# A change to a kernel

A Trainium2 kernel in raw Bass. Each change is traced through the code before it is run; then its result is given, and at the end why.

## The inputs

From the reference program:

~~~python
D_MODEL = 1024
BATCH = 1
SEQ = 256
DEPTH = 1
HEAD_DIM = 64
NSA_HEADS = 8
NSA_KV_GROUPS = 2
NSA_HPG = NSA_HEADS // NSA_KV_GROUPS
NSA_WIDTH = NSA_HEADS * HEAD_DIM
NSA_KV_COLS = NSA_KV_GROUPS * HEAD_DIM
FOX_HEADS = 8
FOX_WIDTH = FOX_HEADS * HEAD_DIM
CMP_BLOCK = 32
CMP_STRIDE = 16
CMP_HIDDEN = 256
SEL_BLOCK = 64
SEL_TOPN = 16
SEL_Q_BLOCK = 32
WINDOW = 512
Q_BLOCK = 128
N_EXPERTS = 32
TOP_K = 4
D_FF = D_MODEL
SWIGLU_LIMIT = 7.0
SWIGLU_ALPHA = 1.702
RMS_EPS = 1e-6
NEG_INF = -1e30
FORCED_SCORE = 1e9
S1 = NSA_WIDTH
S2 = S1 + 6 * NSA_KV_COLS
S3 = S2 + 3 * NSA_HEADS
S4 = S3 + 3 * FOX_WIDTH
S5 = S4 + FOX_HEADS
D_IN = S5 + 2 * D_MODEL
kernel_name = 'hybrid_nsa_fox_moe_block'
~~~

The reference program's inputs, by name, type and shape:

~~~text
x: float32 [1, 256, 1024]
g_attn: float32 [1, 1024]
w_in: float32 [1, 1024, 4896]
qn_nsa: float32 [1, 64]
kn_cmp: float32 [1, 64]
kn_sel: float32 [1, 64]
kn_win: float32 [1, 64]
pos_cmp_k: float32 [1, 32, 64]
w_ck1: float32 [1, 2048, 256]
b_ck1: float32 [1, 256]
w_ck2: float32 [1, 256, 64]
b_ck2: float32 [1, 64]
pos_cmp_v: float32 [1, 32, 64]
w_cv1: float32 [1, 2048, 256]
b_cv1: float32 [1, 256]
w_cv2: float32 [1, 256, 64]
b_cv2: float32 [1, 64]
b_nsa_gate: float32 [1, 24]
qn_fox: float32 [1, 64]
kn_fox: float32 [1, 64]
b_forget: float32 [1, 8]
w_up_nsa: float32 [1, 512, 1024]
w_up_fox: float32 [1, 512, 1024]
b_merge: float32 [1, 2048]
w_out: float32 [1, 1024, 1024]
g_mlp: float32 [1, 1024]
w_router: float32 [1, 1024, 32]
b_router: float32 [1, 32]
w_e_gate: float32 [1, 32, 1024, 1024]
b_e_gate: float32 [1, 32, 1024]
w_e_up: float32 [1, 32, 1024, 1024]
b_e_up: float32 [1, 32, 1024]
w_e_down: float32 [1, 32, 1024, 1024]
b_e_down: float32 [1, 32, 1024]
~~~

## The kernel

This version passes the check below. Parts that the changes do not touch are left out, as marked.

~~~python
from contextlib import ExitStack
import concourse.bass as bass
from concourse import mybir
ALU = mybir.AluOpType
ACT = mybir.ActivationFunctionType
F32 = mybir.dt.float32
I32 = mybir.dt.int32
AX = mybir.AxisListType
P = 128
T = 256
NT = T // P
D = 1024
KD = D // P
DH = 64
DE = DH + 1
HN = 8
G = 2
HF = 8
NC = 16
CMP_BLOCK, CMP_STRIDE = 32, 16
E = 32
C = 64
ROUNDS = T // C
TOPK = 4
# ... lines 25 to 33 left out
R_GA, R_GM, R_PK, R_PV, R_BK1, R_BV1, R_BM = 0, 8, 16, 32, 48, 50, 52
R_QN, R_KC, R_KS, R_KW, R_QF, R_KF, R_ALL = 68, 69, 70, 71, 72, 73, 74
B_GATE, B_CK2, B_CV2, B_ROUTER, B_ALL = 0, 32, 96, 160, 192
def build(nc, a, out):
    with ExitStack() as ctx:
        def sb(name, shape, dt=F32):
            return ctx.enter_context(nc.sbuf_tensor(name, shape, dt))
        def sem(name):
            return ctx.enter_context(nc.semaphore(name))
        banks = [ctx.enter_context(nc.psum_tensor(f"bank{i}", [P, 512], F32)) for i in range(4)]
        bank45 = ctx.enter_context(nc.psum_tensor("bank45", [P, 2, 512], F32))
        bank67 = ctx.enter_context(nc.psum_tensor("bank67", [P, 2, 512], F32))
        PJ = [banks[0], banks[1]]
        S = [banks[2], banks[3]]
        TB = [bank45[:, 0, :], bank45[:, 1, :]]
        OB = [bank67[:, 0, :], bank67[:, 1, :]]
        ring = sb("ring", [P, SLOTS, 4096])
        x = sb("x", [P, NT, D])
        xn = sb("xn", [P, NT, D])
        hT = sb("hT", [P, KD, T])
        rows = sb("rows", [P, 4096])
        heads = sb("heads", [P, 7168])
        late = sb("late", [P, 4096])
        work = sb("work", [P, 2304])
        vrow = sb("vrow", [R_ALL, P])
        vcol = sb("vcol", [P, R_ALL])
        scaled = sb("scaled", [P, 18])
        brow = sb("brow", [1, B_ALL])
        w_c2 = sb("w_c2", [P, 2, 2, DH])
        w_r = sb("w_r", [P, KD, E])
        ident = sb("ident", [P, P])
        causal = sb("causal", [P, T])
        before = sb("before", [P, P])
        upto = sb("upto", [P, P])
        ones = sb("ones", [P, P])
# ... lines 69 to 71 left out
        cneg = sb("cneg", [P, NT, NC])
        slot_no = sb("slot_no", [P, C])
# ... lines 74 to 79 stand in the diff
        o = 0
        q_tok = tok(o, HN); o += NT * HN * DE
# ... lines 82 to 89 left out
        vs = xflat[:, 0:256].rearrange("p (t g d) -> p t g d", t=NT, g=G)
        vw = xflat[:, 256:512].rearrange("p (t g d) -> p t g d", t=NT, g=G)
# ... lines 92 to 98 stand in the diff
            return heads[0:DE, off:off + n * T].rearrange("p (h t) -> p h t", t=T)
        qT, ksT, kwT = feat(0, HN), feat(2048, G), feat(2560, G)
# ... lines 101 to 107 left out
        b_down = heads[0:E, 6144:7168]
# ... lines 109 to 119 left out
        ss = sm_(2); rr = sm_(2); minus_half = sm_(8)
# ... lines 121 to 128 left out
        lg = sm_(64, "p (t e) -> p t e", t=NT); top8 = sm_(16, "p (t e) -> p t e", t=NT)
        above = sm_(64, "p (t e) -> p t e", t=NT)
        tot = sm_(8)
# ... lines 132 to 143 left out
        equal = work[:, 256:320].rearrange("p (t e) -> p t e", t=NT)
        count = work[:, 320:384].rearrange("p (t e) -> p t e", t=NT)
        chosen = work[:, 384:448].rearrange("p (t e) -> p t e", t=NT)
        comb = work[:, 448:512].rearrange("p (t e) -> p t e", t=NT)
        hot = work[:, 512:640].rearrange("p (t s) -> p t s", t=NT)
        hotw = work[:, 640:896].rearrange("p (t u s) -> p t u s", t=NT, u=2)
        hotT = work[:, 896:1152].rearrange("p (t q) -> p t q", t=NT)
# ... lines 151 to 158 stand in the diff
        v_step, a_step, v_loop_step = sem("vector_step"), sem("scalar_step"), sem("vector_loop_step")
        vec_turned, vec_kept = sem("vec_turned"), sem("vec_kept")
        xn_made, xn_turned, hT_made = sem("xn_made"), sem("xn_turned"), sem("hT_made")
        proj_done, proj_read_a, proj_read_v = sem("proj_done"), sem("proj_read_a"), sem("proj_read_v")
        gates_kept, gates_tanh, f_abs, f_exp, f_ln, f_neg = map(sem, (
            "gates_kept", "gates_tanh", "f_abs", "f_exp", "f_ln", "f_neg"))
        f_summed, f_placed = sem("f_summed"), sem("f_placed")
        kv_turned, blk_made, hid_done, hid_in, hid_tanh, hid_made = map(sem, (
            "kv_turned", "blk_made", "hid_done", "hid_in", "hid_tanh", "hid_made"))
        ck_done, ck_kept, ck_turned, ck_ready = map(sem, ("ck_done", "ck_kept", "ck_turned", "ck_ready"))
        turned, kept_a, kept_v = sem("turned"), sem("kept_a"), sem("kept_v")
        cs_done, cs_max, cs_exp, cp_made, cp_turned, cpT_made, co_done, co_kept = map(sem, (
            "cs_done", "cs_max", "cs_exp", "cp_made", "cp_turned", "cpT_made", "co_done", "co_kept"))
        s_done, s_max, p_made, p_turned, pT_made, o_done, o_kept = map(sem, (
            "s_done", "s_max", "p_made", "p_turned", "pT_made", "o_done", "o_kept"))
# ... lines 174 to 179 stand in the diff
        hotw_made, hotw_turned, hotT_made = sem("hotw_made"), sem("hotw_turned"), sem("hotT_made")
        half_done = {m: sem(f"expert_{m}_half_done") for m in ("gate", "up", "down")}
        mat_done = {m: sem(f"expert_{m}_done") for m in ("gate", "up", "down")}
        g_made, sig_made, up_read, eh_made, eh_turned, ehT_made = map(sem, (
            "g_made", "sig_made", "up_read", "eh_made", "eh_turned", "ehT_made"))
        y_kept, spread_done, added, rows_added = map(sem, (
# ... lines 186 to 219 left out
            arrives[name] = (s, n_in[s])
        freed = {"kv": (proj_done, 2), "kw": (proj_done, 4), "q": (proj_done, 6), "ck1": (hid_done, 1),
# ... lines 222 to 228 stand in the diff
        ex_half = {"gate": (0, 1), "up": (2, 3), "down": (4, 5)}
        ex_src = {"gate": "w_e_gate", "up": "w_e_up", "down": "w_e_down"}
        def col(ap, n):
# ... lines 232 to 238 stand in the diff
                for src, c0, w in pieces:
                    sp.dma_start(view[name][:, :, c0:c0 + w], src).then_inc(ring_in[slot_of[name]], 16)
            def expert_loads(e, free):
                for m in ("gate", "up", "down"):
                    src = a[ex_src[m]][0, bass.ds(e, 1)] if not isinstance(e, int) else a[ex_src[m]][0, e:e + 1]
# ... lines 244 to 250 stand in the diff
            last = [b[0] for b in BLOCKS[-SLOTS:]]
            expert_loads(0, lambda m, h: freed[last[ex_half[m][h]]])
            with sp.Fori(1, E) as it:
                expert_loads(it, lambda m, h: ((half_done if h == 0 else mat_done)[m], it))
            sp.wait_ge(route_made, 1)
# ... lines 256 to 259 left out
            sp.wait_ge(rows_added, total)
            sp.dma_start(out[0].rearrange("(t p) n -> p t n", p=P), x[:, :, :]).then_inc(out_sent, 16)
            sp.wait_ge(out_sent, 16)
        @block.gpsimd
        def _(pool):
            n = [0]
            def step(ins):
                n[0] += 1
                ins.then_inc(pool_step, 1)
                pool.wait_ge(pool_step, n[0])
            nc.gpsimd.memset(vrow[:, :], 1.0).then_inc(vrow_set, 1)
            step(nc.gpsimd.memset(minus_half, -0.5))
            step(nc.gpsimd.memset(ident[:, :], 0.0))
            nc.gpsimd.affine_select(out=ident[:, :], in_=ident[:, :], compare_op=ALU.not_equal, fill=1.0,
                                    base=0, pattern=[[-1, P]], channel_multiplier=1).then_inc(consts_made, 1)
            step(nc.gpsimd.memset(ones[:, :], 1.0))
            nc.gpsimd.affine_select(out=upto[:, :], in_=ones[:, :], compare_op=ALU.is_ge, fill=0.0,
                                    base=0, pattern=[[1, P]], channel_multiplier=-1)
            nc.gpsimd.affine_select(out=before[:, :], in_=ones[:, :], compare_op=ALU.is_gt, fill=0.0,
                                    base=0, pattern=[[1, P]], channel_multiplier=-1)
            step(nc.gpsimd.memset(causal[:, :], 0.0))
            nc.gpsimd.affine_select(out=causal[:, :], in_=causal[:, :], compare_op=ALU.is_ge, fill=NEG,
                                    base=P, pattern=[[-1, T]], channel_multiplier=1)
            nc.gpsimd.iota(t_pos[:, :], pattern=[[P, NT]], base=0, channel_multiplier=1,
# ... lines 284 to 289 stand in the diff
            nc.gpsimd.tensor_scalar(cneg[:, :, :], cmask[:, :, :], -1.0, -NEG, ALU.add, ALU.mult)
            step(nc.gpsimd.memset(spread[:, :], 0.0))
            nc.gpsimd.affine_select(out=spread[:, :].rearrange("p (h c) -> p h c", h=HN),
                                    in_=spread[:, :].rearrange("p (h c) -> p h c", h=HN),
                                    compare_op=ALU.not_equal, fill=1.0, base=0,
                                    pattern=[[0, HN], [-1, NC]], channel_multiplier=1)
            step(nc.gpsimd.memset(own_head[:, :], 1.0))
            step(nc.gpsimd.affine_select(out=own_head[:, :], in_=own_head[:, :], compare_op=ALU.is_ge, fill=0.0,
                                         base=0, pattern=[[-NC, HN]], channel_multiplier=1))
            nc.gpsimd.affine_select(out=own_head[:, :], in_=own_head[:, :], compare_op=ALU.is_ge, fill=0.0,
                                    base=NC - 1, pattern=[[NC, HN]], channel_multiplier=-1)
# ... lines 301 to 305 left out
            for g in range(G):
                nc.gpsimd.iota(ck65[:, g, DH:DE], pattern=[[0, 1]], base=CMP_BLOCK - 1, channel_multiplier=CMP_STRIDE,
                               allow_small_or_imprecise_dtypes=True)
            for g in range(G):
                nc.gpsimd.iota(ks_tok[:, :, g, DH:DE], pattern=[[P, NT], [0, 1]], base=0, channel_multiplier=1,
                               allow_small_or_imprecise_dtypes=True)
# ... lines 312 to 318 stand in the diff
        def _(act):
            n = [0]
            def step(ins):
# ... lines 322 to 342 stand in the diff
                b, t, ps = i // 2, i % 2, PJ[i % 2]
                act.wait_ge(proj_done, i + 1)
                dve_before = i if i < 10 else 10
                if i >= 2 and b < 5:
# ... lines 347 to 353 stand in the diff
                    nc.scalar.activation(vs[:, t], kv[:, 3], ACT.Copy)
                    nc.scalar.activation(sq[i % 2][:, 0:P], ps[:, 256:384], ACT.Square).then_inc(proj_read_a, 1)
                elif b == 1:
                    nc.scalar.activation(vw[:, t], ps[:, 128:256].rearrange("p (g d) -> p g d", g=G), ACT.Copy)
                    nc.scalar.activation(gates[:, t], ps[:, 256:288], ACT.Copy).then_inc(gates_kept, 1)
                    nc.scalar.activation(sq[i % 2][:, 0:P], ps[:, 0:128], ACT.Square).then_inc(proj_read_a, 1)
                    if t == 1:
# ... lines 361 to 364 left out
                        nc.scalar.activation(fb[:, :, :], fa[:, :, :], ACT.Exp, scale=-1.0).then_inc(f_exp, 1)
# ... lines 366 to 369 left out
                else:
                    nc.scalar.activation(sq[i % 2], ps[:, :], ACT.Square).then_inc(proj_read_a, 1)
# ... lines 372 to 374 left out
            for u in range(0, len(UNITS), 2):
# ... lines 376 to 379 left out
                if u == 4:
                    act.wait_ge(cs_max, 1)
                    nc.scalar.activation(cp, cp, ACT.Exp).then_inc(cs_exp, 1)
            for m in range(24):
# ... lines 384 to 386 left out
                nc.scalar.activation(pr[m % 2][:, 0:P], sm[m % 2][:, 0:P], ACT.Exp, bias=nmx[:, m % 2, 0:1],
                                     accum_out=sums[:, m, 0:1])
                nc.scalar.activation(pr[m % 2][:, P:384], sm[m % 2][:, P:384], ACT.Exp, bias=nmx[:, m % 2, 1:2],
                                     accum_out=sums[:, m, 1:2]).then_inc(p_made, 1)
# ... lines 391 to 394 left out
            act.wait_ge(o_done, 3)
            act.dma_start(b_down, a["b_e_down"][0]).then_inc(bdown_in, 16)
# ... lines 397 to 404 stand in the diff
            def expert(it, first):
                if not first:
                    keep_y(it)
                act.wait_ge(g_made, it + 1)
# ... lines 409 to 417 stand in the diff
        @block.vector
        def _(dve):
            n = [0]
            def step(ins):
                n[0] += 1
                ins.then_inc(v_step, 1)
                dve.wait_ge(v_step, n[0])
            n_inv = [0]
            def inv_rms(dst, src, width):
# ... lines 427 to 452 stand in the diff
                step(nc.vector.tensor_reduce(ssq[:, 0:n_heads], sq[i % 2][:, 0:n_heads * DH].rearrange("p (h d) -> p h d", d=DH),
                                             AX.X, ALU.add))
                inv_rms(rrq[:, 0:n_heads], ssq[:, 0:n_heads], DH)
                nc.vector.tensor_tensor(dst, ps[:, c0:c0 + n_heads * DH].rearrange("p (h d) -> p h d", d=DH),
                                        col(rrq[:, 0:n_heads], DH), ALU.mult).then_inc(proj_read_v, 1)
# ... lines 458 to 467 left out
            nc.vector.tensor_tensor(fb[:, :, :], fa[:, :, :], gates[:, :, 24:32], ALU.subtract).then_inc(f_neg, 1)
# ... lines 469 to 500 left out
            nc.vector.scalar_tensor_tensor(out=hflat, in0=hid_b, scalar=1.0, in1=hid_a, op0=ALU.add, op1=ALU.mult).then_inc(hid_made, 1)
# ... lines 502 to 508 left out
            nc.vector.tensor_copy(vc16, S[1][0:NC, P:2 * P]).then_inc(ck_kept, 1)
            dve.wait_ge(f_summed, 1)
            nc.vector.tensor_copy(fk_tok[:, :, :, DH], OB[0][:, 0:16].rearrange("p (t h) -> p t h", t=NT)).then_inc(f_placed, 1)
# ... lines 512 to 547 left out
            nc.vector.tensor_tensor(c3, c3, col(csum, NC), ALU.mult).then_inc(cp_made, 1)
# ... lines 549 to 551 left out
            nc.vector.tensor_copy(cpT, S[1][:, 0:T].rearrange("p (t q) -> p t q", t=NT)).then_inc(cpT_made, 1)
            dve.wait_ge(co_done, 1)
            nc.vector.tensor_copy(o_nsa[:, 0, :], OB[0])
            nc.vector.tensor_copy(o_nsa[:, 1, :], OB[1]).then_inc(co_kept, 1)
# ... lines 556 to 565 left out
            def keep_pT(m):
                dve.wait_ge(p_turned, m + 1)
                nc.vector.tensor_copy(prT[m % 2], TB[m % 2][:, 0:384]).then_inc(pT_made, 1)
# ... lines 569 to 592 left out
            for mix in range(2):
                for t2 in range(2):
                    dve.wait_ge(o_turned, 2 * mix + t2 + 1)
                    nc.vector.tensor_copy(oT[mix][:, 2 * t2:2 * t2 + 2, :],
                                          (S, TB)[mix][t2][:, :].rearrange("p (k t) -> p k t", k=2)).then_inc(oT_made, 1)
            dve.wait_ge(merge_made, 16)
            for c in range(KD):
                dve.wait_ge(up_done, c + 1)
                ps = PJ[c % 2]
                step(nc.vector.scalar_tensor_tensor(out=yT[:, c, :], in0=mergeT[:, c, :], scalar=1.0, in1=ps[:, 0:T],
                                                    op0=ALU.add, op1=ALU.mult))
                step(nc.vector.scalar_tensor_tensor(out=tmp_up, in0=mergeT[:, KD + c, :], scalar=1.0, in1=ps[:, T:2 * T],
# ... lines 605 to 639 stand in the diff
                                                      in1=chosen[:, t, :], op0=ALU.add, op1=ALU.mult)
# ... lines 641 to 652 stand in the diff
                step(nc.vector.scalar_tensor_tensor(out=tot[:, 1:2], in0=tot[:, 0:1], scalar=float(C * r), in1=tot[:, 1:2],
                                                    op0=ALU.is_gt, op1=ALU.add))
# ... lines 655 to 668 stand in the diff
                    k[0] += 1
                    ins.then_inc(v_loop_step, 1)
                    dve.wait_ge(v_loop_step, it * CHAIN + k[0])
                e = it if isinstance(it, int) else it & (E - 1)
                rv = route[:, :].rearrange("p (s j) -> p s j", j=4)
                rcols = rv[:, it:it + 2, :] if isinstance(it, int) else rv[:, bass.ds(it, 2), :]
                chain(nc.vector.tensor_copy(now.rearrange("p (s j) -> p s j", j=4), rcols))
                dve.wait_ge(gathered, it + 1)
                for t in range(NT):
                    last = nc.vector.tensor_scalar(hot[:, t, :], slot_no[:, :], now[:, 4 + t:5 + t], None, ALU.is_equal)
                last.then_inc(hot_made, 1)
                if not first:
                    dve.wait_ge(hotw_turned, it)
                for t in range(NT):
# ... lines 683 to 689 stand in the diff
                dve.wait_ge(mat_done["up"], it + 1)
                nc.vector.tensor_scalar(e_u, banks[2][:, :], LIMIT, -LIMIT, ALU.min, ALU.max).then_inc(up_read, 1)
                dve.wait_ge(up_read, it + 1)
                dve.wait_ge(g_made, it + 1)
                chain(nc.vector.scalar_tensor_tensor(out=e_u, in0=e_u, scalar=1.0, in1=e_g, op0=ALU.add, op1=ALU.mult))
                dve.wait_ge(sig_made, it + 1)
                nc.vector.tensor_tensor(e_h, e_u, e_sig, ALU.mult).then_inc(eh_made, 1)
                next_sel(it, chain)
                dve.wait_ge(eh_turned, it + 1)
                nc.vector.tensor_copy(e_hT, bank45[:, 0, :].rearrange("p (k h s) -> p k h s", h=2, s=C)).then_inc(ehT_made, 1)
                keep_x(it + 1)
                assert k[0] == CHAIN
            def next_sel(it, chain):
                e1 = (it + 1) & (E - 1)
                col_e = ident[0:E, e1:e1 + 1] if isinstance(e1, int) else ident[0:E, bass.ds(e1, 1)]
                chain(nc.vector.tensor_copy(e_sel, col_e.to_broadcast([E, C])))
# ... lines 706 to 711 stand in the diff
                    dve.wait_ge(spread_done, i * 4 + j + 1)
                    ins = nc.vector.tensor_tensor(x[:, t, 512 * h:512 * h + 512], x[:, t, 512 * h:512 * h + 512],
                                                  bank67[:, j % 2, :], ALU.add)
                    if j != 2:
# ... lines 716 to 725 stand in the diff
                expert(it, False)
            add_rows(dve.value_load(total_i[0:1, 1:2], min_val=E - 1, max_val=ROUNDS * E - 1))
# ... lines 728 to 748 stand in the diff
                    pe.wait_ge(proj_read_a, i - 1)
                    pe.wait_ge(proj_read_v, min(i - 1, 10))
                wait_block(pe, name)
                w = view[name]
# ... lines 753 to 758 stand in the diff
            project(1, "kv", 512)
            project(2, "kw", 288)
# ... lines 761 to 793 left out
            mm(OB[0][:, 8:16], upto[:, :], fb[:, 1, :], start=False, stop=True).then_inc(f_summed, 1)
# ... lines 795 to 799 left out
            mm(S[1][:, 0:P], spread[:, :], vc16, start=True, stop=True).then_inc(ck_turned, 1)
# ... lines 801 to 836 left out
            def scores(m):
# ... lines 838 to 841 left out
                mm(S[m % 2][:, P:384], q[:, h, P:T], k[:, g, :], start=True, stop=True).then_inc(s_done, 1)
# ... lines 843 to 897 left out
            for c in range(KD):
                if c >= 2:
                    pe.wait_ge(y_made, c - 1)
                for mix, name in enumerate(("up_nsa", "up_fox")):
                    wait_block(pe, name)
                    for k in range(4):
# ... lines 904 to 943 stand in the diff
                    for t in range(NT):
                        last = mm(banks[0][:, C * k:C * k + C], xn[:, t, P * k:P * k + P], hot[:, t, :], start=(t == 0), stop=(t == NT - 1))
                last.then_inc(gathered, 1)
            def product(m, bank, lhs, it, halves=(0, 1)):
                biased = m != "down"
                for h in halves:
# ... lines 950 to 956 left out
                    for k in range(4):
                        kk = 4 * h + k
# ... lines 959 to 962 left out
            def scatter(i):
                pe.wait_ge(y_kept, i + 1)
                pe.wait_ge(hotT_made, i + 1)
                for j in range(4):
# ... lines 967 to 969 left out
                    mm(bank67[:, j % 2, :], hotT[C * h:C * h + C, t, :], e_y[C * h:C * h + C, :], start=True, stop=True).then_inc(spread_done, 1)
            def x_of(kk):
                return e_x[:, kk, :]
            def h_of(kk):
                return e_hT[:, kk % 4, kk // 4, :]
# ... lines 975 to 981 stand in the diff
                gather(it + 1)
                pe.wait_ge(hotw_made, it + 1)
                for t in range(NT):
                    last = nc.tensor.transpose(bank45[:, 1, P * t:P * t + P], hotw[:, t, :, :].rearrange("p u s -> p (u s)"), ident[:, :])
                last.then_inc(hotw_turned, 1)
                pe.wait_ge(eh_made, it + 1)
                for k in range(4):
                    last = nc.tensor.transpose(bank45[:, 0, P * k:P * k + P], e_h[:, P * k:P * k + P], ident[:, :])
# ... lines 990 to 1002 stand in the diff
_INS = ['x', 'g_attn', 'w_in', 'qn_nsa', 'kn_cmp', 'kn_sel', 'kn_win', 'pos_cmp_k', 'w_ck1', 'b_ck1', 'w_ck2', 'b_ck2',
# ... lines 1004 to 1021 left out
~~~

## The check

Each version is built for the chip and then run in the instruction-level simulator with its race detector on. The run must end, and the outputs must be finite and agree with the reference within bounds. A version can fail by a data race, a semaphore race, a deadlock, NaN or inf, wrong values, a read of memory that it has not written, or a refusal by the build. The simulator fills memory that was never written with NaN and refuses most reads of bytes that still belong to an earlier tile.

## Change 1, to the kernel above

~~~diff
--- before.py
+++ after.py
@@ -74,6 +74,8 @@
         t_pos = sb("t_pos", [P, NT])
         small = sb("small", [P, 640])
         route = sb("route", [P, (ROUNDS * E + 2) * 4])
+        in_tile = sb("in_tile", [P, NT * E])
+        round_off = sb("round_off", [P, ROUNDS])
         total_i = sb("total_i", [1, 2], I32)
         def tok(off, n):
             return rows[:, off:off + NT * n * DE].rearrange("p (t h d) -> p t h d", t=NT, h=n)
@@ -92,7 +94,7 @@
         fv = xflat[:, 512:1536].rearrange("p (t h d) -> p t h d", t=NT, h=HF)
         kc_dup = xflat[:, 1536:2048].rearrange("p (t g u d) -> p t g u d", t=NT, g=G, u=2)
         vc_dup = late[:, 2048:2560].rearrange("p (t g u d) -> p t g u d", t=NT, g=G, u=2)
-        e_rows = late[0:E, 0:2048].rearrange("p (m n) -> p m n", m=2)
+        e_rows = late[0:E, 2048:4096].rearrange("p (m n) -> p m n", m=2)
         v_block = late[:, 2560:3072].rearrange("p (h d) -> p h d", h=HN)
         mergeT = late[:, :].rearrange("p (c t) -> p c t", t=T)
         def feat(off, n):
@@ -151,8 +153,9 @@
         combT = work[0:E, 1152:1408].rearrange("p (t q) -> p t q", t=NT)
         e_sel = work[0:E, 1408:1472]
         rv0 = route[:, 0:4]
-        x_in, vec_in, small_in, ebias_in, bdown_in, out_sent = map(sem, (
-            "x_in", "vec_in", "small_in", "ebias_in", "bdown_in", "out_sent"))
+        x_in = [sem(f"x_in{t}") for t in range(NT)]
+        vec_in, small_in, ebias_in, bdown_in, out_sent = map(sem, (
+            "vec_in", "small_in", "ebias_in", "bdown_in", "out_sent"))
         ring_in = [sem(f"ring_in{i}") for i in range(SLOTS)]
         vrow_set, pool_step, consts_made = map(sem, ("vrow_set", "pool_step", "consts_made"))
         mean_made, inv_made = sem("mean_made"), sem("inv_made")
@@ -174,6 +177,7 @@
         merge_done, merge_made = sem("merge_done"), sem("merge_made")
         o_turned, oT_made, up_done, y_made, out_done, x1_made = map(sem, (
             "o_turned", "oT_made", "up_done", "y_made", "out_done", "x1_made"))
+        squared, summed, lg_moved, lg_exp, comb_made = map(sem, ("squared", "summed", "lg_moved", "lg_exp", "comb_made"))
         lg_done, sel_made, pos_done, route_made, comb_turned, combT_made, bd_done, bd_added = map(sem, (
             "lg_done", "sel_made", "pos_done", "route_made", "comb_turned", "combT_made", "bd_done", "bd_added"))
         hot_made, gathered, ex_made = sem("hot_made"), sem("gathered"), sem("ex_made")
@@ -222,7 +226,7 @@
                  "cv1": (hid_done, 2), "fk": (proj_done, 8), "fq": (proj_done, 10), "fv": (proj_done, 12)}
         for i in range(4):
             freed[f"merge{i}"] = (merge_done, 4 * i + 4)
-        freed |= {"up_nsa": (up_done, KD), "up_fox": (up_done, KD), "out0": (out_done, 1), "out1": (out_done, 2)}
+        freed |= {"up_nsa": (up_done, KD), "up_fox": (up_done, KD), "out0": (out_done, 2), "out1": (out_done, 4)}
         def wait_block(eng, name):
             s, v = arrives[name]
             eng.wait_ge(ring_in[s], v)
@@ -232,7 +236,17 @@
             return ap.unsqueeze(2).to_broadcast([ap.shape[0], ap.shape[1], n])
         @block.sync
         def _(sp):
-            sp.dma_start(x[:, :, :], a["x"][0].rearrange("(t p) n -> p t n", p=P)).then_inc(x_in, 16)
+            for t in range(NT):
+                sp.dma_start(x[:, t, :], a["x"][0, P * t:P * t + P, :]).then_inc(x_in[t], 16)
+            sp.wait_ge(vrow_set, 1)
+            for r0, nr, name in ((R_GA, 8, "g_attn"), (R_GM, 8, "g_mlp"), (R_BK1, 2, "b_ck1"), (R_BV1, 2, "b_cv1"),
+                                 (R_BM, 16, "b_merge")):
+                sp.dma_start(vrow[r0:r0 + nr, :], a[name][0].rearrange("(r n) -> r n", r=nr)).then_inc(vec_in, 16)
+            for r0, name in ((R_QN, "qn_nsa"), (R_KC, "kn_cmp"), (R_KS, "kn_sel"), (R_KW, "kn_win"),
+                             (R_QF, "qn_fox"), (R_KF, "kn_fox")):
+                sp.dma_start(vrow[r0:r0 + 1, 0:DH], a[name]).then_inc(vec_in, 16)
+            for r0, name in ((R_PK, "pos_cmp_k"), (R_PV, "pos_cmp_v")):
+                sp.dma_start(vrow[r0:r0 + 16, :], a[name][0].rearrange("(r u) d -> r (u d)", u=2)).then_inc(vec_in, 16)
             for i, (name, pieces, k, n) in enumerate(BLOCKS):
                 if i >= SLOTS:
                     sp.wait_ge(*freed[BLOCKS[i - SLOTS][0]])
@@ -244,7 +258,7 @@
                     src = src.rearrange("o (k p) n -> p (o k) n", p=P)
                     for h in range(2):
                         s = ex_half[m][h]
-                        sp.wait_ge(x_in, 16)
+                        sp.wait_ge(vrow_set, 1)
                         sp.wait_ge(*free(m, h))
                         sp.dma_start(ring[:, s, :].rearrange("p (k n) -> p k n", k=4),
                                      src[:, 4 * h:4 * h + 4, :]).then_inc(ring_in[s], 16)
@@ -284,6 +298,11 @@
                            allow_small_or_imprecise_dtypes=True)
             nc.gpsimd.iota(slot_no[:, :], pattern=[[1, C]], base=0, channel_multiplier=0,
                            allow_small_or_imprecise_dtypes=True)
+            nc.gpsimd.iota(round_off[:, :], pattern=[[-C, ROUNDS]], base=-1, channel_multiplier=0,
+                           allow_small_or_imprecise_dtypes=True)
+            nc.gpsimd.memset(route[:, ROUNDS * E * 4:], 0.0)
+            step(nc.gpsimd.memset(in_tile[:, :], 1.0))
+            nc.gpsimd.memset(in_tile[:, E:E + 1], 0.0)
             step(nc.gpsimd.memset(cmask[:, :, :], 1.0))
             step(nc.gpsimd.affine_select(out=cmask[:, :, :], in_=cmask[:, :, :], compare_op=ALU.is_ge, fill=0.0,
                                          base=1 - CMP_BLOCK, pattern=[[P, NT], [-CMP_STRIDE, NC]], channel_multiplier=1))
@@ -312,7 +331,7 @@
                 last = nc.gpsimd.iota(kw_tok[:, :, g, DH:DE], pattern=[[P, NT], [0, 1]], base=0, channel_multiplier=1,
                                       allow_small_or_imprecise_dtypes=True)
             last.then_inc(consts_made, 1)
-            for i, r in enumerate([rr] + [rrq[:, 0:G]] * 4 + [rrq] * 4 + [ck_r[0:NC, :]] + [rrq] * 2 + [rr]):
+            for i, r in enumerate([rr[:, 0:1], rr[:, 1:2]] + [rrq[:, 0:G]] * 4 + [rrq] * 4 + [ck_r[0:NC, :]] + [rrq] * 2 + [rr[:, 0:1], rr[:, 1:2]]):
                 pool.wait_ge(mean_made, i + 1)
                 nc.gpsimd.tensor_tensor(r, r, minus_half[0:r.shape[0], 0:r.shape[1]], ALU.pow).then_inc(inv_made, 1)
         @block.scalar
@@ -322,21 +341,20 @@
                 n[0] += 1
                 ins.then_inc(a_step, 1)
                 act.wait_ge(a_step, n[0])
-            act.wait_ge(vrow_set, 1)
-            for r0, nr, name in ((R_GA, 8, "g_attn"), (R_GM, 8, "g_mlp"), (R_BK1, 2, "b_ck1"), (R_BV1, 2, "b_cv1"),
-                                 (R_BM, 16, "b_merge")):
-                act.dma_start(vrow[r0:r0 + nr, :], a[name][0].rearrange("(r n) -> r n", r=nr)).then_inc(vec_in, 16)
-            for r0, name in ((R_PK, "pos_cmp_k"), (R_PV, "pos_cmp_v")):
-                act.dma_start(vrow[r0:r0 + 16, :], a[name][0].rearrange("(r u) d -> r (u d)", u=2)).then_inc(vec_in, 16)
-            for r0, name in ((R_QN, "qn_nsa"), (R_KC, "kn_cmp"), (R_KS, "kn_sel"), (R_KW, "kn_win"),
-                             (R_QF, "qn_fox"), (R_KF, "kn_fox")):
-                act.dma_start(vrow[r0:r0 + 1, 0:DH], a[name]).then_inc(vec_in, 16)
             for c0, w, name in ((B_GATE, 24, "b_nsa_gate"), (B_GATE + 24, 8, "b_forget"), (B_CK2, DH, "b_ck2"),
                                 (B_CV2, DH, "b_cv2"), (B_ROUTER, E, "b_router")):
                 act.dma_start(brow[:, c0:c0 + w], a[name]).then_inc(small_in, 16)
             act.dma_start(w_c2[:, 0, :, :], a["w_ck2"][0].rearrange("(c p) n -> p c n", p=P)).then_inc(small_in, 16)
             act.dma_start(w_c2[:, 1, :, :], a["w_cv2"][0].rearrange("(c p) n -> p c n", p=P)).then_inc(small_in, 16)
             act.dma_start(w_r[:, :, :], a["w_router"][0].rearrange("(k p) n -> p k n", p=P)).then_inc(small_in, 16)
+            def square_out(t):
+                return late[:, D * t:D * t + D]
+            def square_rows(t):
+                nc.scalar.activation(square_out(t), x[:, t, :],
+                                     ACT.Square, accum_out=ss[:, t:t + 1]).then_inc(squared, 1)
+            for t in range(NT):
+                act.wait_ge(x_in[t], 16)
+                square_rows(t)
             def two(ap):
                 return ap.unsqueeze(2).to_broadcast([P, G, 2, DH])
             for i in range(12):
@@ -347,7 +365,7 @@
                     act.wait_ge(proj_read_v, dve_before - 1)
                 if b == 0:
                     if t == 0:
-                        act.wait_ge(xn_turned, 1)
+                        act.wait_ge(xn_turned, 4)
                     kv = ps[:, :].rearrange("p (j g d) -> p j g d", j=4, g=G)
                     nc.scalar.activation(kc_dup[:, t], two(kv[:, 0]), ACT.Copy)
                     nc.scalar.activation(vc_dup[:, t], two(kv[:, 1]), ACT.Copy)
@@ -397,8 +415,11 @@
             act.wait_ge(y_made, KD)
             act.dma_start(e_rows[:, 0, :], a["b_e_gate"][0]).then_inc(ebias_in, 16)
             act.dma_start(e_rows[:, 1, :], a["b_e_up"][0]).then_inc(ebias_in, 16)
-            act.wait_ge(sel_made, 1)
-            nc.scalar.activation(lg[:, :, :], lg[:, :, :], ACT.Exp).then_inc(sel_made, 1)
+            for t in range(NT):
+                act.wait_ge(summed, t + 1)
+                square_rows(t)
+            act.wait_ge(lg_moved, 1)
+            nc.scalar.activation(lg[:, :, :], lg[:, :, :], ACT.Exp).then_inc(lg_exp, 1)
             def keep_y(done):
                 act.wait_ge(mat_done["down"], done)
                 nc.scalar.activation(e_y, banks[3][:, :], ACT.Copy).then_inc(y_kept, 1)
@@ -409,9 +430,9 @@
                 nc.scalar.activation(e_sig, e_g, ACT.Sigmoid, scale=SWISH).then_inc(sig_made, 1)
                 act.wait_ge(hotw_turned, it + 1)
                 nc.scalar.activation(hotT, bank45[:, 1, 0:T].rearrange("p (t q) -> p t q", t=NT), ACT.Copy).then_inc(hotT_made, 1)
+            expert(0, True)
             act.wait_ge(route_made, 1)
             total = act.value_load(total_i[0:1, 0:1], min_val=E, max_val=ROUNDS * E)
-            expert(0, True)
             with act.Fori(1, total) as it:
                 expert(it, False)
             keep_y(total)
@@ -427,26 +448,25 @@
                 nc.vector.tensor_scalar(dst, src, 1.0 / width, EPS, ALU.mult, ALU.add).then_inc(mean_made, 1)
                 n_inv[0] += 1
                 dve.wait_ge(inv_made, n_inv[0])
-            def norm_rows(made):
+            def norm_row_tile(t, made):
+                inv_rms(rr[:, t:t + 1], ss[:, t:t + 1], D)
+                nc.vector.tensor_scalar(xn[:, t, :], x[:, t, :], rr[:, t:t + 1], None, ALU.mult).then_inc(made, 1)
+            def keep_hT(gain_col, bank_list, base):
                 for t in range(NT):
-                    step(nc.vector.tensor_tensor_reduce(xn[:, t, :], x[:, t, :], x[:, t, :], 1.0, 0.0,
-                                                        ALU.mult, ALU.add, ss[:, t:t + 1]))
-                inv_rms(rr, ss, D)
-                for t in range(NT):
-                    nc.vector.tensor_scalar(xn[:, t, :], x[:, t, :], rr[:, t:t + 1], None, ALU.mult).then_inc(made, 1)
-            def keep_hT(gain_col, bank_list, turned_sem, base):
-                for j in range(4):
-                    dve.wait_ge(turned_sem, base + 1)
-                    nc.vector.tensor_tensor(hT[:, 2 * j:2 * j + 2, :], bank_list[j][:, :].rearrange("p (k t) -> p k t", k=2),
-                                            col(vcol[:, gain_col + 2 * j:gain_col + 2 * j + 2], T), ALU.mult).then_inc(hT_made, 1)
-            dve.wait_ge(x_in, 16)
-            norm_rows(xn_made)
+                    for j in range(2):
+                        dve.wait_ge(xn_turned, base + 2 * t + j + 1)
+                        nc.vector.tensor_tensor(hT[:, 4 * j:4 * j + 4, P * t:P * t + P],
+                                                bank_list[2 * t + j][:, :].rearrange("p (k q) -> p k q", k=4),
+                                                col(vcol[:, gain_col + 4 * j:gain_col + 4 * j + 4], P), ALU.mult).then_inc(hT_made, 1)
+            for t in range(NT):
+                dve.wait_ge(squared, t + 1)
+                norm_row_tile(t, xn_made)
             dve.wait_ge(vec_turned, 1)
             step(nc.vector.tensor_copy(vcol[:, :], TB[0][:, 0:R_ALL]))
             nc.vector.tensor_scalar(scaled[:, 0:16], vcol[:, R_BM:R_BM + 16], 0.5, None, ALU.mult)
             nc.vector.tensor_scalar(scaled[:, 16:17], vcol[:, R_QN:R_QN + 1], SCALE, None, ALU.mult)
             nc.vector.tensor_scalar(scaled[:, 17:18], vcol[:, R_QF:R_QF + 1], SCALE, None, ALU.mult).then_inc(vec_kept, 1)
-            keep_hT(R_GA, [PJ[0], PJ[1], S[0], S[1]], xn_turned, 0)
+            keep_hT(R_GA, [PJ[0], PJ[1], S[0], S[1]], 0)
             def head_norm(i, c0, n_heads, dst):
                 ps = PJ[i % 2]
                 dve.wait_ge(proj_read_a, i + 1)
@@ -605,35 +625,39 @@
                                                     op0=ALU.add, op1=ALU.mult))
                 nc.vector.tensor_tensor(yT[:, c, :], yT[:, c, :], tmp_up, ALU.add).then_inc(y_made, 1)
                 dve.wait_ge(y_made, c + 1)
-            dve.wait_ge(out_done, 2)
-            for t in range(NT):
+            for t in range(NT):
+                dve.wait_ge(out_done, 3 + t)
                 for h in range(2):
-                    step(nc.vector.scalar_tensor_tensor(out=x[:, t, 512 * h:512 * h + 512], in0=(S, TB)[t][h][:, :], scalar=0.5,
-                                                        in1=x[:, t, 512 * h:512 * h + 512], op0=ALU.mult, op1=ALU.add))
-            norm_rows(x1_made)
-            keep_hT(R_GM, [PJ[0], PJ[1], OB[0], OB[1]], xn_turned, 1)
-            dve.wait_ge(lg_done, 1)
-            step(nc.vector.tensor_copy(lg[:, :, :], TB[0][:, 0:64].rearrange("p (t e) -> p t e", t=NT)))
+                    last = nc.vector.scalar_tensor_tensor(out=x[:, t, 512 * h:512 * h + 512], in0=(S, TB)[t][h][:, :], scalar=0.5,
+                                                          in1=x[:, t, 512 * h:512 * h + 512], op0=ALU.mult, op1=ALU.add)
+                last.then_inc(summed, 1)
+            for t in range(NT):
+                dve.wait_ge(squared, NT + t + 1)
+                norm_row_tile(t, x1_made)
+            keep_hT(R_GM, [PJ[0], PJ[1], OB[0], OB[1]], 4)
+            logits = TB[0][:, 0:64].rearrange("p (t e) -> p t e", t=NT)
+            dve.wait_ge(lg_done, 2)
+            step(nc.vector.tensor_copy(lg[:, :, :], logits))
             for t in range(NT):
                 last = nc.vector.max(top8[:, t, :], lg[:, t, :])
             step(last)
-            for t in range(NT):
-                step(nc.vector.tensor_scalar(above[:, t, :], lg[:, t, :], top8[:, t, 3:4], None, ALU.is_gt))
-                step(nc.vector.tensor_reduce(tot[:, t:t + 1], above[:, t, :], AX.X, ALU.add))
-                step(nc.vector.tensor_scalar(tot[:, 2 + t:3 + t], tot[:, t:t + 1], -1.0, float(TOPK), ALU.mult, ALU.add))
-                step(nc.vector.tensor_scalar(equal[:, t, :], lg[:, t, :], top8[:, t, 3:4], None, ALU.is_equal))
-                step(nc.vector.tensor_tensor_scan(count[:, t, :], ones[:, 0:E], equal[:, t, :], 0.0, ALU.mult, ALU.add))
-                step(nc.vector.scalar_tensor_tensor(out=count[:, t, :], in0=count[:, t, :], scalar=tot[:, 2 + t:3 + t],
-                                                    in1=equal[:, t, :], op0=ALU.is_le, op1=ALU.mult))
-                step(nc.vector.tensor_tensor(chosen[:, t, :], above[:, t, :], count[:, t, :], ALU.add))
-                last = nc.vector.tensor_scalar(lg[:, t, :], lg[:, t, :], top8[:, t, 0:1], None, ALU.subtract)
-            last.then_inc(sel_made, 1)
-            dve.wait_ge(sel_made, 2)
-            step(nc.vector.tensor_tensor(comb[:, :, :], lg[:, :, :], chosen[:, :, :], ALU.mult))
-            step(nc.vector.tensor_reduce(tot[:, 4:6], comb[:, :, :], AX.X, ALU.add))
+            fourth = top8[:, :, TOPK - 1:TOPK].to_broadcast([P, NT, E])
+            nc.vector.tensor_tensor(equal, lg[:, :, :], fourth, ALU.is_equal)
+            step(nc.vector.tensor_tensor(above[:, :, :], lg[:, :, :], fourth, ALU.is_gt))
+            nc.vector.tensor_tensor(lg[:, :, :], lg[:, :, :], top8[:, :, 0:1].to_broadcast([P, NT, E]), ALU.subtract).then_inc(lg_moved, 1)
+            step(nc.vector.tensor_reduce(tot[:, 0:2], above[:, :, :], AX.X, ALU.add))
+            nc.vector.tensor_scalar(tot[:, 2:4], tot[:, 0:2], -1.0, float(TOPK), ALU.mult, ALU.add)
+            step(nc.vector.tensor_tensor_scan(work[:, 320:384], in_tile[:, :], work[:, 256:320], 0.0, ALU.mult, ALU.add))
+            step(nc.vector.tensor_tensor(count, count, col(tot[:, 2:4], E), ALU.is_le))
+            step(nc.vector.tensor_tensor(count, count, equal, ALU.mult))
+            nc.vector.tensor_tensor(chosen, above[:, :, :], count, ALU.add).then_inc(sel_made, 1)
+            dve.wait_ge(sel_made, 1)
+            dve.wait_ge(lg_exp, 1)
+            step(nc.vector.tensor_tensor(comb, lg[:, :, :], chosen, ALU.mult))
+            step(nc.vector.tensor_reduce(tot[:, 4:6], comb, AX.X, ALU.add))
             step(nc.vector.reciprocal(tot[:, 6:8], tot[:, 4:6]))
-            nc.vector.tensor_tensor(comb[:, :, :], comb[:, :, :], col(tot[:, 6:8], E), ALU.mult).then_inc(sel_made, 1)
-            dve.wait_ge(sel_made, 3)
+            nc.vector.tensor_tensor(comb, comb, col(tot[:, 6:8], E), ALU.mult).then_inc(comb_made, 1)
+            dve.wait_ge(comb_made, 1)
             dve.wait_ge(pos_done, 1)
             for t in range(NT):
                 last = nc.vector.scalar_tensor_tensor(out=above[:, t, :], in0=TB[1][:, E * t:E * t + E], scalar=1.0,
@@ -641,12 +665,14 @@
             step(last)
             steps = ROUNDS * E
             rt = route[:, 0:steps * 4].rearrange("p (r e j) -> p r e j", r=ROUNDS, e=E)
-            nc.vector.memset(route[:, steps * 4:], 0.0)
-            for r in range(ROUNDS):
-                for t in range(NT):
-                    nc.vector.tensor_scalar(rt[:, r, :, t], above[:, t, :], -1.0 - C * r, None, ALU.add)
-                    last = nc.vector.tensor_copy(rt[:, r, :, 2 + t], comb[:, t, :])
+            for t in range(NT):
+                nc.vector.tensor_tensor(rt[:, :, :, t], above[:, t, :].unsqueeze(1).to_broadcast([P, ROUNDS, E]),
+                                        col(round_off[:, :], E), ALU.add)
+                last = nc.vector.tensor_copy(rt[:, :, :, 2 + t], comb[:, t, :].unsqueeze(1).to_broadcast([P, ROUNDS, E]))
             step(last)
+            for t in range(NT):
+                last = nc.vector.tensor_scalar(hot[:, t, :], slot_no[:, :], rv0[:, t:t + 1], None, ALU.is_equal)
+            last.then_inc(hot_made, 1)
             step(nc.vector.tensor_reduce(tot[:, 0:1], TB[1][:, 2 * E:3 * E], AX.X, ALU.max))
             step(nc.vector.tensor_scalar(tot[:, 1:2], tot[:, 0:1], float(C), None, ALU.is_gt))
             for r in range(2, ROUNDS):
@@ -655,14 +681,9 @@
             step(nc.vector.tensor_scalar(tot[:, 2:3], tot[:, 1:2], float(E), float(E), ALU.mult, ALU.add))
             step(nc.vector.tensor_scalar(tot[:, 3:4], tot[:, 2:3], -1.0, None, ALU.add))
             nc.vector.tensor_copy(total_i[:, :], tot[0:1, 2:4]).then_inc(route_made, 1)
+            step(nc.vector.tensor_copy(e_sel, ident[0:E, 0:1].to_broadcast([E, C])))
             dve.wait_ge(comb_turned, 1)
-            nc.vector.tensor_copy(combT, OB[0][0:E, 0:T].rearrange("p (t q) -> p t q", t=NT)).then_inc(combT_made, 1)
-            dve.wait_ge(bd_done, 1)
-            for t in range(NT):
-                for h in range(2):
-                    last = nc.vector.tensor_tensor(x[:, t, 512 * h:512 * h + 512], x[:, t, 512 * h:512 * h + 512],
-                                                   banks[2 * t + h][:, :], ALU.add)
-            last.then_inc(bd_added, 1)
+            nc.vector.tensor_copy(combT, bank45[0:E, 1, T:2 * T].rearrange("p (t q) -> p t q", t=NT)).then_inc(combT_made, 1)
             def expert(it, first):
                 k = [0]
                 def chain(ins):
@@ -683,7 +704,9 @@
                     last = nc.vector.tensor_scalar(hotw[:, t, :, :], slot_no[:, :].unsqueeze(1).to_broadcast([P, 2, C]),
                                                    now[:, t:t + 1], now[:, 2 + t:3 + t], ALU.is_equal, ALU.mult)
                 last.then_inc(hotw_made, 1)
-                if not first:
+                if first:
+                    add_biases()
+                else:
                     add_rows(it - 1)
                 dve.wait_ge(mat_done["gate"], it + 1)
                 nc.vector.tensor_scalar(e_g, banks[1][:, :], LIMIT, None, ALU.min).then_inc(g_made, 1)
@@ -706,6 +729,13 @@
             def keep_x(i):
                 dve.wait_ge(gathered, i + 1)
                 nc.vector.tensor_tensor(e_x, banks[0][:, :].rearrange("p (k s) -> p k s", s=C), col(vcol[:, R_GM:R_GM + KD], C), ALU.mult).then_inc(ex_made, 1)
+            def add_biases():
+                for t in range(NT):
+                    dve.wait_ge(bd_done, t + 1)
+                    for h in range(2):
+                        last = nc.vector.tensor_tensor(x[:, t, 512 * h:512 * h + 512], x[:, t, 512 * h:512 * h + 512],
+                                                       bank67[:, h, :], ALU.add)
+                    last.then_inc(bd_added, 1)
             def add_rows(i):
                 for j in range(4):
                     t, h = j // 2, j % 2
@@ -716,10 +746,6 @@
                         ins.then_inc(rows_added if j == 3 else added, 1)
             dve.wait_ge(route_made, 1)
             total = dve.value_load(total_i[0:1, 0:1], min_val=E, max_val=ROUNDS * E)
-            for t in range(NT):
-                last = nc.vector.tensor_scalar(hot[:, t, :], slot_no[:, :], rv0[:, t:t + 1], None, ALU.is_equal)
-            last.then_inc(hot_made, 1)
-            step(nc.vector.tensor_copy(e_sel, ident[0:E, 0:1].to_broadcast([E, C])))
             keep_x(0)
             expert(0, True)
             with dve.Fori(1, total) as it:
@@ -728,21 +754,20 @@
         @block.tensor
         def _(pe):
             mm = nc.tensor.matmul
-            def turn_rows(bank_list):
-                for j in range(4):
-                    for k in range(2):
-                        for t in range(NT):
-                            last = nc.tensor.transpose(bank_list[j][:, 256 * k + P * t:256 * k + P * t + P],
-                                                       xn[:, t, P * (2 * j + k):P * (2 * j + k) + P], ident[:, :])
-                return last
+            def turn_rows(t, bank_list):
+                for j in range(2):
+                    for k in range(4):
+                        c = P * (4 * j + k)
+                        last = nc.tensor.transpose(bank_list[2 * t + j][:, P * k:P * k + P], xn[:, t, c:c + P], ident[:, :])
+                    last.then_inc(xn_turned, 1)
             pe.wait_ge(consts_made, 1)
             pe.wait_ge(vec_in, 16 * 13)
             nc.tensor.transpose(TB[0][:, 0:R_ALL], vrow[:, :], ident[0:R_ALL, 0:R_ALL]).then_inc(vec_turned, 1)
-            pe.wait_ge(xn_made, NT)
-            turn_rows([PJ[0], PJ[1], S[0], S[1]]).then_inc(xn_turned, 1)
+            for t in range(NT):
+                pe.wait_ge(xn_made, t + 1)
+                turn_rows(t, [PJ[0], PJ[1], S[0], S[1]])
             pe.wait_ge(hT_made, 4)
             pe.wait_ge(consts_made, 2)
-            pe.wait_ge(small_in, 16 * 8)
             def project(i, name, n):
                 ps, t = PJ[i % 2], i % 2
                 if i >= 2:
@@ -753,6 +778,7 @@
                 for k in range(KD):
                     last = mm(ps[:, 0:n], hT[:, k, P * t:P * t + P], w[:, k, :], start=(k == 0), stop=(k == KD - 1))
                 if name == "kw":
+                    pe.wait_ge(small_in, 16 * 8)
                     last = mm(ps[:, 256:288], ones[0:1, :], brow[:, 0:32], start=False, stop=True, skip_group_check=True)
                 last.then_inc(proj_done, 1)
             project(0, "kv", 512)
@@ -904,40 +930,30 @@
                         last = mm(PJ[c % 2][:, T * mix:T * mix + T], view[name][:, k, P * c:P * c + P], oT[mix][:, k, :],
                                   start=(k == 0), stop=(k == 3))
                 last.then_inc(up_done, 1)
+            pe.wait_ge(y_made, KD)
             for half in range(2):
                 wait_block(pe, f"out{half}")
-                for k in range(4):
-                    kk = 4 * half + k
-                    pe.wait_ge(y_made, KD)
-                    for t in range(NT):
-                        for h in range(2):
+                for t in range(NT):
+                    for h in range(2):
+                        for k in range(4):
+                            kk = 4 * half + k
                             last = mm((S, TB)[t][h][:, :], yT[:, kk, P * t:P * t + P], view[f"out{half}"][:, k, 512 * h:512 * h + 512],
-                                      start=(kk == 0), stop=(kk == KD - 1), skip_group_check=True)
-                last.then_inc(out_done, 1)
-            pe.wait_ge(x1_made, NT)
-            turn_rows([PJ[0], PJ[1], OB[0], OB[1]]).then_inc(xn_turned, 1)
-            pe.wait_ge(hT_made, 8)
-            for t in range(NT):
+                                      start=(kk == 0), stop=(kk == KD - 1))
+                    last.then_inc(out_done, 1)
+            for t in range(NT):
+                pe.wait_ge(x1_made, t + 1)
+                turn_rows(t, [PJ[0], PJ[1], OB[0], OB[1]])
+            for t in range(NT):
+                pe.wait_ge(hT_made, 6 + 2 * t)
                 for k in range(KD):
                     mm(TB[0][:, E * t:E * t + E], hT[:, k, P * t:P * t + P], w_r[:, k, :], start=(k == 0), stop=False)
-                last = mm(TB[0][:, E * t:E * t + E], ones[0:1, :], brow[:, B_ROUTER:B_ROUTER + E], start=False, stop=True)
-            last.then_inc(lg_done, 1)
+                mm(TB[0][:, E * t:E * t + E], ones[0:1, :], brow[:, B_ROUTER:B_ROUTER + E], start=False, stop=True).then_inc(lg_done, 1)
             pe.wait_ge(sel_made, 1)
             mm(TB[1][:, 0:E], before[:, :], chosen[:, 0, :], start=True, stop=True)
             mm(TB[1][:, E:2 * E], ones[:, :], chosen[:, 0, :], start=True, stop=False)
             mm(TB[1][:, E:2 * E], before[:, :], chosen[:, 1, :], start=False, stop=True)
             mm(TB[1][:, 2 * E:3 * E], ones[:, :], chosen[:, 0, :], start=True, stop=False)
             mm(TB[1][:, 2 * E:3 * E], ones[:, :], chosen[:, 1, :], start=False, stop=True).then_inc(pos_done, 1)
-            pe.wait_ge(sel_made, 3)
-            for t in range(NT):
-                last = nc.tensor.transpose(OB[0][0:E, P * t:P * t + P], comb[:, t, :], ident[:, :])
-            last.then_inc(comb_turned, 1)
-            pe.wait_ge(combT_made, 1)
-            pe.wait_ge(bdown_in, 16)
-            for t in range(NT):
-                for h in range(2):
-                    last = mm(banks[2 * t + h][:, :], combT[:, t, :], b_down[:, 512 * h:512 * h + 512], start=True, stop=True)
-            last.then_inc(bd_done, 1)
             def gather(i):
                 pe.wait_ge(hot_made, i + 1)
                 for k in range(KD):
@@ -975,7 +991,9 @@
             def expert(it, first):
                 pe.wait_ge(ex_made, it + 1)
                 product("gate", banks[1], x_of, it, (0,))
-                if not first:
+                if first:
+                    bias_rows()
+                else:
                     scatter(it - 1)
                 product("gate", banks[1], x_of, it, (1,))
                 product("up", banks[2], x_of, it)
@@ -990,13 +1008,25 @@
                 last.then_inc(eh_turned, 1)
                 pe.wait_ge(ehT_made, it + 1)
                 product("down", banks[3], h_of, it)
-            pe.wait_ge(bd_added, 1)
+            def bias_rows():
+                pe.wait_ge(combT_made, 1)
+                pe.wait_ge(bdown_in, 16)
+                for t in range(NT):
+                    if t:
+                        pe.wait_ge(bd_added, t)
+                    for h in range(2):
+                        last = mm(bank67[:, h, :], combT[:, t, :], b_down[:, 512 * h:512 * h + 512], start=True, stop=True)
+                    last.then_inc(bd_done, 1)
+            gather(0)
+            pe.wait_ge(comb_made, 1)
+            pe.wait_ge(route_made, 1)
+            for t in range(NT):
+                last = nc.tensor.transpose(bank45[0:E, 1, T + P * t:T + P * t + P], comb[:, t, :], ident[:, :])
+            last.then_inc(comb_turned, 1)
             pe.wait_ge(ebias_in, 32)
-            pe.wait_ge(route_made, 1)
+            expert(0, True)
             total = pe.value_load(total_i[0:1, 0:1], min_val=E, max_val=ROUNDS * E)
             last_step = pe.value_load(total_i[0:1, 1:2], min_val=E - 1, max_val=ROUNDS * E - 1)
-            gather(0)
-            expert(0, True)
             with pe.Fori(1, total) as it:
                 expert(it, False)
             scatter(last_step)
~~~

### Trace

1. The hunks in order.
   - `in_tile` [P,64] and `round_off` [P,4] are new.
   - `e_rows` moves to `late` columns 2048:4096.
   - `x_in` becomes two semaphores. `squared`, `summed`, `lg_moved`, `lg_exp`, `comb_made` are new.
   - `freed` for out0/out1 becomes 2 and 4.
   - SP loads x per tile and takes over the vector DMAs. Its expert wait moves to `vrow_set`.
   - Pool adds an iota and memsets, and its inverse list grows.
   - ACT squares rows into `late` 0:2048. `xn_turned` becomes 4. ACT's `expert(0, True)` goes before its load of `total`.
   - DVE norms per tile, routing is batched, `hot` and `e_sel` come earlier, and biases are added inside expert 0.
   - PE transposes per tile, reorders the out matmuls, and moves `gather(0)`, the comb transpose and the bias matmuls.

2. Space. The new tensors take 256 + 16 bytes. Printed tensors other than `ring` sum to about 107,040 B. `ex_half` names slots 0 to 5, so six slots add 98,304 B, giving 205,344 B. The usable space is about 208 KiB. The hidden declarations (lines 69-71) and `SLOTS` are left out; masks of a few hundred bytes fit.

3. Input loads. The DMAs on `vec_in` number 5 + 6 + 2 = 13, and PE waits `16 * 13`. `small_in` gets 5 + 3 = 8, and its wait now stands in project for "kw", before `brow[:, 0:32]`. Projects "kv" use only `hT` and the ring. The vrow memset is ordered by SP's `wait_ge(vrow_set, 1)`. Each `x_in[t]` has one DMA, so a wait for 16 is full landing.

4. Does DVE read x without waiting for its DMA? It waits `squared >= t+1`. That increment sits on an ACT instruction issued after `act.wait_ge(x_in[t], 16)`, so the order is transitive.

5. Pool inverse list. It holds 2 + 4 + 4 + 1 + 2 + 2 = 15 entries, one more per norm than before (13). DVE calls `inv_rms` twice per norm, so 15 also. `rr[:, 0:1]` and `rr[:, 1:2]` match t = 0, 1 at both ends. `minus_half[0:128, 0:1]` has the right shape.

6. First transposes. `turn_rows(0)` fills PJ0, PJ1 and `turn_rows(1)` fills S0, S1, each 4 x 128 = 512 columns. `xn_turned` goes 1..4. DVE waits base + 2t + j + 1 = 1..4 and writes `hT[:, 4j:4j+4, 128t:...]` with gains 4j..4j+3, the same chunks as `c = P*(4*j+k)`. `hT_made` reaches 4, which PE awaits. ACT overwrites the xn alias only after `xn_turned` 4, so all transposes have read it.

7. `late`. The first squares write 0:2048 at the start, ahead of any attention work that depends on xn. The second squares write there after `y_made` KD, when DVE has finished reading `mergeT`. Might `yT` lie there while PE still multiplies? The old `e_rows` DMAs landed in 0:2048, partitions 0:32, at exactly that time in passing code, so yT does not cover it. Might `yT` lie in 2048:4096, now hit by e_rows? `yT[:, c]` is written before `mergeT[:, KD + c]` is read, so an alias with that half would already spoil the second product. Square outputs and `e_rows` are disjoint. The placement of the expert buffers is left out.

8. Out matmuls. `out_done` is 1, 2 after half 0 and 3, 4 after half 1. DVE waits 3 + t, and tile t's banks (S for 0, TB for 1) are then complete. While DVE reads S, PE writes TB, different banks. Each of the four groups has its own bank, so `start=(kk == 0)` clears nobody else's bits, and dropping `skip_group_check` leaves one open group per zero region. Ring releases at 2 and 4 match the last readers.

9. Second norm. `summed` t+1 allows the square, giving `squared` 3, 4 = NT + t + 1. DVE has waited `out_done` 4 before it writes xn. ACT rewrites ss only after DVE's earlier read, through the chain to `summed`. xn_turned 5..8 matches base 4. hT_made 6 and 8 cover tile 0 and tile 1. `lg_done` reaches 2.

10. Routing. `fourth` broadcasts [P,2,1] to [P,2,32]. `equal` is work 256:320 and `count` 320:384, so the scan over 64 columns spans both tiles. `in_tile[:, 32] = 0` resets the state there: 0*state + equal. `count <= need` times `equal` gives the old tie rule. The in-place subtraction of lg follows the step on `above`; `equal` was issued earlier on VectorE, a strict FIFO queue. For `tot[:, 2:4]`, the scan's step stands before is_le reads it. ACT's Exp waits `lg_moved`, and comb waits `lg_exp`.

11. Who orders Pool's `in_tile` and `round_off`? The memset of column 32 is followed by the stepped cmask memset, and DVE has waited `inv_made`, which Pool posts later. The iota is before the stepped memset. In these Pool ops each core works only on its own 16 partitions, so no cross-core read arises. The route tail 512:520 is disjoint from DVE's 0:512.

12. Route values. `round_off` is -1 - 64r, and `rt[:, :, :, t]` is [P,4,32], matching both broadcasts. For r = 0 the result is above - 1 and for r = 3 above - 193, as before. The step precedes `hot` reading `rv0` as a pointer scalar, which a same-engine read needs by the Trainium skill's VectorE page.

13. Bank use from `gather(0)`. It writes banks[0] (PJ0), whose last reader, keep_hT, is behind `hT_made` 8. The comb transpose writes bank45 bank 1 columns 256:512. DVE's read of `TB[1]` 64:96 ends before `route_made`, which PE awaits. DVE's combT copy waits `comb_turned`; later PE writes to that bank need `hotw_made`, issued after it.

14. Deadlock question for expert 0. DVE: combT, then keep_x(0) waits gathered 1, already issued by PE before comb. PE: ex_made 1, gate half 0, bias_rows with combT_made; bd_done 1. DVE add_biases, bd_added 1, PE t = 1, bd_done 2, and DVE goes on. In `scatter(0)`, PE writes bank67 after `eh_made` 1, which DVE posts after both bias additions. `hot` is rewritten only after `gathered` 1. `e_sel` is written before `ex_made`. The chain count is unchanged because add_biases uses no chain.

15. Late loads of `total`. PE waits `route_made` before its value_loads, and ACT waits it after expert(0), where its work needs only `g_made` and the others. No cycle arises.

16. The riskiest new access is the ACT square into `late` beside running out matmuls and the `e_rows` DMA. `act.wait_ge(y_made, KD)`, `wait_ge(summed, t + 1)` and the disjoint columns close it. Next is the bias through bank67, closed by `bd_added` and `eh_made`. The remaining doubt is hidden aliases of `late`. The forecast is a pass.

Verdict before the run: it passes the check (chance of passing: 88 in 100).

### Result

The version passed the check.

## Why change 1 passed

A near version failed with a data race:

~~~text
RaceCondition: Single-core race (core 0)
WRITE(late) without proper synchronization with prior op WRITE(late) that updates ebias_in to 16, but this WRITE only waited on ebias_in >= 0. The prior op is SDMA packets on HWDGE queue of Activation (qActDynamicHW) engines 0,1,2,3,4,5,6,7,8,9,10,11,12,13,14,15 (#9 on engine 0).
Prior Instruction I-497 : ACT DMACopy wait:S[y_made]>=8 out=[dt.float32@late_set:[[4096, 32], [1, 1024]]] in=[dt.float32@in_b_e_gate_dram_set:[[1024, 32], [1, 1024]]] queue=qActDynamicHW mode=Copy oob_is_err=True cce_op=AluOpType.bypass single_packet=False ant_dge_precooked=True  update:S[ebias_in]+=16
[cut]
~~~

From that version to this one:

~~~diff
--- before.py
+++ after.py
@@ -95,5 +95,5 @@
         kc_dup = xflat[:, 1536:2048].rearrange("p (t g u d) -> p t g u d", t=NT, g=G, u=2)
         vc_dup = late[:, 2048:2560].rearrange("p (t g u d) -> p t g u d", t=NT, g=G, u=2)
-        e_rows = late[0:E, 0:2048].rearrange("p (m n) -> p m n", m=2)
+        e_rows = late[0:E, 2048:4096].rearrange("p (m n) -> p m n", m=2)
         v_block = late[:, 2560:3072].rearrange("p (h d) -> p h d", h=HN)
         mergeT = late[:, :].rearrange("p (c t) -> p c t", t=T)
~~~

The tightest place is `late`. ACT queues two DMAs into `e_rows`, then runs `square_rows(t)`, which writes `late[:, D * t:D * t + D]`, columns 0:1024 and 1024:2048. Between them ACT waits only on `summed`. No wait on `ebias_in` stands between a DMA and a square, so only separate columns keep the writes apart. `e_rows = late[0:E, 2048:4096]` provides that.

The near version had `late[0:E, 0:2048]`. Its message names the prior op: the `b_e_gate` DMA, 32 partitions by 1024 columns, with the later write having "only waited on ebias_in >= 0". The later instruction is cut; it is likely the square of tile 0, which would overwrite columns 0:1024. The rule comes from the message and the DMA skill page: a DMA's data has landed only at its full semaphore count, and issuing it earlier from ACT does not order it before an ACT compute write.

In the kernel before the change the low columns were safe, since no printed ACT instruction wrote `late` after those DMAs. The new columns hold the second half of `mergeT`, whose last read precedes `y_made` 8, and ACT waits `y_made, KD` before issuing the DMAs. PE waits `ebias_in, 32` before expert 0. A chip run of either version is not run.

The trace in hindsight. The forecast was right. Step 7 decided it with "Square outputs and `e_rows` are disjoint", and step 16 named that access as the riskiest.

Step 2 is false in its total: "giving 205,344 B" leaves out the 272 B of `in_tile` and `round_off`. The printed tensors with them come to 107,312 B, and six ring slots make 205,616 B, still below about 208 KiB. That step also rested on the left-out value of `SLOTS` and on guessed masks.

Step 7's placement of `yT` was inferred, since its declaration is not printed, and the expert buffers' places were left open. The pass settles for the simulator that space suffices and that no hidden alias of `late` collides.

To carry over. When a change adds an engine write into a float32 buffer that an earlier DMA from the same engine's queue also fills, check that the columns are disjoint or that the DMA's full semaphore count is waited for first.
